# A change to a kernel

A Trainium2 kernel in raw Bass for eight cores. Each change is traced through the code before it is run; then its result is given, and at the end why.

## The inputs

From the reference program:

~~~python
D_MODEL = 1024
BATCH = 2
SEQ = 8192
DEPTH = 2
MIX_WIDTH = D_MODEL
HEAD_DIM = 64
ATTN_HEADS = 8
ATTN_KV_HEADS = 2
ATTN_REP = ATTN_HEADS // ATTN_KV_HEADS
ATTN_WIDTH = ATTN_HEADS * HEAD_DIM
KV_WIDTH = ATTN_KV_HEADS * HEAD_DIM
WINDOW = 128
BLOCK = 128
ATTN_SCALE = HEAD_DIM ** -0.5
GMLP_HEADS = 4
GMLP_WIDTH = GMLP_HEADS * HEAD_DIM
CHUNK = 128
POOL_GROUPS = 4
POOL_GROUP_DIM = 64
POOL_WIDTH = POOL_GROUPS * POOL_GROUP_DIM
POOL_WINDOWS = (2, 4, 8, 16)
IN_WIDTH = ATTN_WIDTH + 2 * KV_WIDTH + 2 * GMLP_WIDTH + POOL_WIDTH
D_FF = 2816
EPS = 1e-6
kernel_name = "hybrid_macaron_swa_gmlp_pool"
def setup_inputs(seed: int = 0) -> dict:
    key = jax.random.key(seed)
    ks = jax.random.split(key, 24)
    f32 = jnp.float32
    def nrm(k, shape, scale):
        return jax.random.normal(k, shape, f32) * scale
    def gain(k, shape):
        return 1.0 + 0.02 * jax.random.normal(k, shape, f32)
    return {
        "x": jax.random.normal(ks[0], (BATCH, SEQ, D_MODEL), f32),
        "ffn1_norm": gain(ks[1], (DEPTH, D_MODEL)),
        "ffn1_w_gate": nrm(ks[2], (DEPTH, D_MODEL, D_FF), D_MODEL ** -0.5),
        "ffn1_w_up": nrm(ks[3], (DEPTH, D_MODEL, D_FF), D_MODEL ** -0.5),
        "ffn1_w_down": nrm(ks[4], (DEPTH, D_FF, D_MODEL), D_FF ** -0.5),
        "mix_norm": gain(ks[5], (DEPTH, D_MODEL)),
        "w_in": nrm(ks[6], (DEPTH, D_MODEL, IN_WIDTH), D_MODEL ** -0.5),
        "attn_sinks": nrm(ks[7], (DEPTH, ATTN_HEADS), 0.5),
        "gmlp_v_norm": gain(ks[8], (DEPTH, GMLP_WIDTH)),
        "gmlp_w_s": nrm(ks[9], (DEPTH, GMLP_HEADS, CHUNK, CHUNK), CHUNK ** -0.5),
        "gmlp_b": gain(ks[10], (DEPTH, GMLP_HEADS, CHUNK)),
        "pool_w": nrm(ks[11], (DEPTH, POOL_GROUPS, POOL_GROUP_DIM, POOL_GROUP_DIM), POOL_GROUP_DIM ** -0.5),
        "pool_scale": gain(ks[12], (DEPTH, POOL_WIDTH)),
        "w_out": nrm(ks[13], (DEPTH, MIX_WIDTH, D_MODEL), MIX_WIDTH ** -0.5),
        "ffn2_norm": gain(ks[14], (DEPTH, D_MODEL)),
        "ffn2_w_gate": nrm(ks[15], (DEPTH, D_MODEL, D_FF), D_MODEL ** -0.5),
        "ffn2_w_up": nrm(ks[16], (DEPTH, D_MODEL, D_FF), D_MODEL ** -0.5),
        "ffn2_w_down": nrm(ks[17], (DEPTH, D_FF, D_MODEL), D_FF ** -0.5),
        "final_norm": gain(ks[18], (D_MODEL,)),
    }
~~~

## The kernel

This version passes the check below. Parts that the changes do not touch are left out, as marked.

~~~python
import contextlib
import numpy as np
import concourse.bass as bass
import concourse.mybir as mybir
from concourse.bass_utils import run_bass_kernel_spmd
F32 = mybir.dt.float32
BF16 = mybir.dt.bfloat16
AF = mybir.ActivationFunctionType
ALU = mybir.AluOpType
AX = mybir.AxisListType
ENGS = ("pe", "act", "dve", "pool", "sp")
D = 1024
DFF = 2816
NFC = DFF // 128
DEPTH = 2
SEQ = 8192
BATCH = 2
NCORES = 8
OWN = 2048
HALO = 256
T = OWN + HALO
NB = T // 128
OWNB = HALO // 128
SPLIT = 9
HT = 9 * 128
MXB = 3
MXT = MXB * 128
EPS = 1e-6
QUARTERS = [6, 6, 5, 5]
NCV = 78
HEAD_PERM = [0, 4, 1, 5, 2, 6, 3, 7]
MASKV = -1.0e30
NFRONT = 6
FILLS = 2
SKEW = 2
NWS = 4
NMS = 2
TABLE = {"silu": 18, "tanh": 0, "exp": 0, "gelu": 11, "sqrt": 3}
HAS_TANH = (0, 11, 18)
class Res:
    __slots__ = ("writer", "readers")
    def __init__(self):
        self.writer = None
        self.readers = []
class Handle:
    __slots__ = ("pool", "i", "res", "users", "left", "order")
    def __init__(self, pool):
        self.pool = pool
        self.i = None
        self.res = Res()
        self.users = []
        self.left = 0
class BufPool:
    def __init__(self, n, exclusive=False):
        self.n = n
        self.exclusive = exclusive
        self.cur = [None] * n
        self.sems = None
        self.queue = []
        self.turn = 0
    def new(self):
        return Handle(self)
class Task:
    __slots__ = ("id", "eng", "instrs", "deps", "dur", "cls", "sem", "opens", "handles", "func",
                 "start", "fin", "idx", "val", "nleft", "outs", "nbytes", "lag", "xpose")
class Prog:
    def __init__(self, nc):
        self.nc = nc
        self.tasks = []
        self.n_dma_sem = 0
        self.cls = 1
    def new_dma_sem(self):
        self.n_dma_sem += 1
        return self.n_dma_sem - 1
    def add(self, eng, instrs, dur, rd=(), wr=(), func=None, sem=None, nbytes=0, cls=None, lag=0.0, xpose=False, after=()):
        t = Task()
        t.id = len(self.tasks)
        t.eng, t.instrs, t.dur, t.func, t.sem, t.nbytes = eng, list(instrs), dur, func, sem, nbytes
        t.cls = self.cls if cls is None else cls
        t.lag = lag
        t.xpose = xpose
        t.opens, t.handles = [], []
        deps = set()
        def plain(x, write):
            if isinstance(x, Handle):
                if not x.users:
                    t.opens.append(x)
                    x.order = len(x.pool.queue)
                    x.pool.queue.append(x)
                if t not in x.users:
                    x.users.append(t)
                    t.handles.append(x)
                write = write or x.pool.exclusive
                x = x.res
            if write:
                if x.writer is not None:
                    deps.add(x.writer)
                deps.update(x.readers)
                x.writer = t
                x.readers = []
            else:
                if x.writer is not None:
                    deps.add(x.writer)
                x.readers.append(t)
        for x in rd:
            plain(x, False)
        for x in wr:
            plain(x, True)
        deps.update(after)
        deps.discard(t)
        t.deps = deps
        t.outs = []
        t.start = t.fin = None
        self.tasks.append(t)
        return t
    def schedule(self):
        for t in self.tasks:
            t.nleft = len(t.deps)
            for d in t.deps:
                d.outs.append(t)
# ... lines 121 to 159 left out
        while left:
            pick = None
            for e in ENGS:
                cand = None
                fe = free[e]
                for t in avail[e]:
# ... lines 166 to 169 left out
                    if e in ("pe", "sp"):
                        key = (s, t.cls, t.id)
                    else:
                        key = (s, r, t.id)
# ... lines 174 to 203 left out
            dur = t.dur
            if e == "act" and t.func is not None:
                ok = table in HAS_TANH if t.func == "tanh" else table == TABLE[t.func]
                if not ok:
                    dur += 1.35
                    table = TABLE[t.func]
            t.start = s
            free[e] = s + dur
# ... lines 212 to 235 left out
    def emit(self, finals):
# ... lines 237 to 265 left out
        with contextlib.ExitStack() as st:
            esem = {e: st.enter_context(nc.semaphore("s_" + e)) for e in ENGS if e != "sp"}
            dsem = [st.enter_context(nc.semaphore("d%d" % i)) for i in range(self.n_dma_sem)]
# ... lines 269 to 284 left out
            def _(e):
                run("pe", e)
            @block.scalar
            def _(e):
                run("act", e)
            @block.vector
            def _(e):
                run("dve", e)
            @block.gpsimd
            def _(e):
                run("pool", e)
            @block.sync
            def _(e):
                run("sp", e)
                for t in finals:
                    e.wait_ge(dsem[t.sem], t.val)
def split_tiles(b0, b1, mx=MXB):
    n = b1 - b0
    k = -(-n // mx)
    base, rem = divmod(n, k)
    out = []
    b = b0
    for i in range(k):
        s = base + (1 if i < rem else 0)
        out.append((b, b + s))
        b += s
    return out
def t_mm(*ns):
    return sum(max(n / 2400.0 + 0.0025, 0.056) for n in ns)
def t_act(n, ap=0):
    return 0.19 + 0.093 * ap + n / 1200.0
def t_dve(n):
    return 0.15 + n / 960.0
def t_pool(n):
    return 0.19 + n * 0.0017
def build_program():
    nc = bass.Bass("TRN2", target_bir_lowering=False)
    def din(name, shape):
        return nc.dram_tensor(name, list(shape), F32, kind="ExternalInput").ap()
# ... lines 324 to 335 left out
    out_d = nc.dram_tensor("out", [128, OWN // 128, 8, 128], F32, kind="ExternalOutput").ap()
    with contextlib.ExitStack() as st:
        def sb(name, shape, dt):
            return st.enter_context(nc.sbuf_tensor("s_" + name, list(shape), dt))
        X = sb("X", [128, NB, 8, 128], F32)
        H = sb("H", [128, 8, T], BF16)
        aT = sb("aT", [128, max(QUARTERS), HT], BF16)
        FW = sb("FW", [128, NWS, 2048], BF16)
        MW = sb("MW", [128, NMS, 2048], BF16)
        QT = sb("QT", [128, 4, HT], BF16)
        KP = sb("KP", [128, 2, HT + 128], BF16)
        VP = sb("VP", [128, 10, 2, 128], BF16)
        GUT = sb("GUT", [128, 2, HT], BF16)
        GVN = sb("GVN", [128, 9, 256], BF16)
        PTt = sb("PTt", [128, 1, 16 + MXT], F32)
        dT = sb("dT", [128, 1, MXT], BF16)
        carry = sb("carry", [128, 2, 16], F32)
        Eb = sb("Eb", [128, 2, 2, 256], F32)
        Pm = sb("Pm", [128, 2, 512], BF16)
        PTs = sb("PTs", [128, 8, 4, 128], BF16)
        tgb = sb("tgb", [128, 3, 256], F32)
        stm = sb("stm", [128, 2, MXT], F32)
        sqb = sb("sqb", [128, 2, 2, MXT], BF16)
        accb = sb("accb", [128, 2, MXT], F32)
        smb = sb("smb", [128, 4, 16], F32)
        gst = sb("gst", [128, 16], F32)
        t16 = sb("t16", [128, 16], F32)
        cvec = sb("cvec", [128, NCV], F32)
        nsink = sb("nsink", [128, 16], F32)
        poolc = sb("poolc", [128, 32], F32)
        vng = sb("vng", [128, 256], F32)
        WT = sb("WT", [128, 512], BF16)
        biasB = sb("biasB", [128, 256], F32)
        BD = sb("BD", [128, 256], BF16)
        masks = sb("masks", [128, 512], BF16)
        onesm = sb("onesm", [128, 128], BF16)
        epsc = sb("epsc", [128, 2], F32)
        PS = st.enter_context(nc.psum_tensor("PS", [128, 8, 512], F32))
        P = Prog(nc)
        pF = BufPool(4, exclusive=True)
        pG = BufPool(4, exclusive=True)
        pFW = BufPool(NWS)
        pFW.sems = [P.new_dma_sem() for _ in range(NWS)]
        pMW = BufPool(NMS)
        pMW.sems = [P.new_dma_sem() for _ in range(NMS)]
        pst = BufPool(2)
        psq = BufPool(2)
        pacc = BufPool(1)
        pE = BufPool(2)
        pPm = BufPool(2)
        pPm.sems = [P.new_dma_sem() for _ in range(2)]
        pPTs = BufPool(8)
        ptg = BufPool(3)
        psm = BufPool(4)
        def fb(h):
            return PS[:, h.i, :]
        def gb(h):
            return PS[:, 4 + h.i, :]
        rX = [[Res() for _ in range(8)] for _ in range(NB)]
        rH = [[Res() for _ in range(8)] for _ in range(NB)]
        rA = {}
        rQ, rGU, rKP, rVP, rGV = {}, {}, {}, {}, {}
        rPT = [Res()] * 2
        rdT = [Res()] * 2
        rcar, rgst, rt16 = Res(), Res(), Res()
        def rs(d, *keys):
            out = []
            for k in keys:
                if k not in d:
                    d[k] = Res()
                out.append(d[k])
            return out
        rc, rcb, rks, rcv, reps, rvng, rbias, rWT, rBD, rmk = [Res() for _ in range(10)]
        def I(name, *a, **kw):
            return lambda e: getattr(e, name)(*a, **kw)
        def mm(out, lhsT, rhs, start, stop):
            return lambda e: e.matmul(out(), lhsT=lhsT(), rhs=rhs(), start=start, stop=stop)
        def xs(a0, a1, k):
            return X[:, a0:a1, k, :]
        def tv(ap):
            return ap.rearrange("p (b t) -> p b t", t=128)
        tiles0 = split_tiles(0, SPLIT) + split_tiles(SPLIT, NB)
        loads = []
        xsem = [P.new_dma_sem() for _ in tiles0]
        def load_x(i, k0, k1, after=()):
            b0, b1 = tiles0[i]
            return P.add("sp", [I("dma_start", out=X[:, b0:b1, k0:k1, :], in_=xT_d[:, b0:b1, k0:k1, :])], 0.1,
                         wr=[rX[b][k] for b in range(b0, b1) for k in range(k0, k1)],
                         sem=xsem[i] if k0 == 0 else P.new_dma_sem(), nbytes=512 * (b1 - b0) * 128 * (k1 - k0) * 0.6, after=after)
        P.add("dve", [I("memset", epsc[:, 0:1], EPS)], 0.2, wr=[reps])
        P.add("sp", [I("dma_start", out=cvec[:], in_=cvec_d)], 0.1, wr=[rcv], sem=P.new_dma_sem(), nbytes=40000)
        x0 = [load_x(0, 0, 4), load_x(0, 4, 8)]
        xa = [load_x(i, 0, 8) for i in (1, 2)]
        P.add("dve", [I("memset", onesm[:], 1.0 / D)], 0.2, wr=[rks])
        P.add("act", [lambda e: e.activation(out=epsc[:, 1:2], in_=epsc[:, 0:1], func=AF.Sqrt)], 0.25, rd=[reps], wr=[Res()], func="sqrt", cls=0)
        gate = {1: x0, 2: xa[0:1], 3: xa[1:2]}
        def rest(w3):
            P.add("sp", [
                I("dma_start", out=poolc[:], in_=poolc_d),
            ], 0.1, rd=[rcv], wr=[rc], sem=P.new_dma_sem(), nbytes=20000, after=[w3])
            for i in range(3, len(tiles0)):
                load_x(i, 0, 8, after=[w3])
        def consts_layer(l):
            after = [t for t in P.tasks if t.sem == "ring"][7:8] if l == 0 else []
            P.add("sp", [I("dma_start", out=vng[:], in_=vng_d[:, l * 256:(l + 1) * 256])], 0.1, wr=[rvng], sem=P.new_dma_sem(), nbytes=131072, after=after)
            P.add("sp", [I("dma_start", out=biasB[:], in_=biasB_d[:, l * 256:(l + 1) * 256])], 0.1, wr=[rbias], sem=P.new_dma_sem(), nbytes=131072, after=after)
            P.add("pool", [I("dma_start", out=WT[:], in_=wsT_d[:, l * 512:(l + 1) * 512])], 1.0, wr=[rWT], sem=P.new_dma_sem(), nbytes=131072, after=after)
            P.add("pool", [I("dma_start", out=BD[:], in_=poolbd_d[:, l * 256:(l + 1) * 256])], 1.0, wr=[rBD], sem=P.new_dma_sem(), nbytes=65536, after=after)
            P.add("pool", [lambda e: e.affine_select(out=WT[:].rearrange("p (a i) -> p a i", i=128), in_=WT[:].rearrange("p (a i) -> p a i", i=128),
                                                     pattern=[[0, 4], [1, 128]], compare_op=ALU.is_ge, fill=0.0, base=0, channel_multiplier=-1)],
                  2.0, wr=[rWT])
            if l == 0:
                P.add("pool", [I("dma_start", out=masks[:], in_=masks_d)], 1.0, wr=[rmk], sem=P.new_dma_sem(), nbytes=131072, after=after)
                P.add("dve", [I("tensor_scalar", out=nsink[:], in0=cvec[:, 62:78], scalar1=-1.0, scalar2=None, op0=ALU.mult)],
                      0.2, rd=[rcv], wr=[rcb])
                P.add("dve", [I("memset", KP[64:128, 0, :], 0.0), I("memset", KP[0:64, 1, :], 0.0),
                              I("memset", VP[:, :, 0, 64:128], 0.0), I("memset", VP[:, :, 1, 0:64], 0.0)], 3.0, wr=[rcb])
        def cv(col, n=1):
            return cvec[:, col:col + n]
        def norm_tile(b0, b1, gcol, dst, dres, cls=0, direct=False):
            t0, t1 = b0 * 128, b1 * 128
            NT = t1 - t0
            def square(i):
                q = psq.new()
                P.add("act", [lambda e, : e.activation(out=sqb[:, q.i, :, 0:NT].rearrange("p k (b t) -> p b k t", t=128),
                                                                in_=X[:, b0:b1, 2 * i:2 * i + 2, :], func=AF.Square)],
                      t_act(2 * NT), rd=[rX[b][k] for b in range(b0, b1) for k in (2 * i, 2 * i + 1)], wr=[q], cls=cls)
                return q
            def lane(ap):
                return ap[:, :, 0:NT]
            if direct:
                h = pG.new()
                for i in range(4):
                    q = square(i)
                    P.add("pe", [mm(lambda: gb(h)[:, 0:NT], lambda: onesm[:], lambda q=q, j=j: sqb[:, q.i, j, 0:NT],
                                    i == 0 and j == 0, i == 3 and j == 1) for j in range(2)],
                          t_mm(NT, NT), rd=[q, rks], wr=[h], cls=cls)
            else:
                ac = pacc.new()
                q0 = square(0)
                q1 = square(1)
                P.add("pool", [lambda e: e.tensor_tensor(out=lane(accb), in0=lane(sqb[:, q0.i, :, :]), in1=lane(sqb[:, q1.i, :, :]), op=ALU.add)],
                      t_pool(2 * NT), rd=[q0, q1], wr=[ac], cls=cls)
                for i in (2, 3):
                    q = square(i)
                    P.add("pool", [lambda e, q=q: e.tensor_tensor(out=lane(accb), in0=lane(accb), in1=lane(sqb[:, q.i, :, :]), op=ALU.add)],
                          t_pool(2 * NT), rd=[q], wr=[ac], cls=cls)
                r = psq.new()
                P.add("pool", [lambda e: e.tensor_tensor(out=sqb[:, r.i, 0, 0:NT], in0=accb[:, 0, 0:NT], in1=accb[:, 1, 0:NT], op=ALU.add)],
                      t_pool(NT), rd=[ac], wr=[r], cls=cls)
                h = pG.new()
                P.add("pe", [mm(lambda: gb(h)[:, 0:NT], lambda: onesm[:], lambda: sqb[:, r.i, 0, 0:NT], True, True)],
                      t_mm(NT), rd=[r, rks], wr=[h], cls=cls)
            P.add("act", [lambda e: e.activation(out=gb(h)[:, 0:NT], in_=gb(h)[:, 0:NT], func=AF.Sqrt, bias=epsc[:, 0:1], scale=1.0)],
                  t_act(NT, 1), rd=[reps], wr=[h], func="sqrt", cls=cls)
            P.add("dve", [lambda e: e.reciprocal(out=gb(h)[:, 0:NT], in_=gb(h)[:, 0:NT])], 0.15 + NT / 160.0, wr=[h], cls=cls)
            for k in range(8):
                P.add("dve", [lambda e, k=k: e.scalar_tensor_tensor(out=dst(k), in0=xs(b0, b1, k), scalar=cv(gcol + k),
                                                                     in1=tv(gb(h)[:, 0:NT]), op0=ALU.mult, op1=ALU.mult)],
                      t_dve(NT), rd=[h, rcv] + [rX[b][k] for b in range(b0, b1)], wr=dres(k), cls=cls)
        def norm_half(b0, b1, gcol, direct=False):
            for (a0, a1) in split_tiles(b0, b1):
                norm_tile(a0, a1, gcol, lambda k, a0=a0, a1=a1: tv(H[:, k, a0 * 128:a1 * 128]),
                          lambda k, a0=a0, a1=a1: [rH[b][k] for b in range(a0, a1)], direct=direct)
        def ffn(fid, hb0, b0, b1, mode, tail=None):
            tl = split_tiles(b0, b1)
            def gate_up(w, j, a0, a1):
                t0, t1 = a0 * 128, a1 * 128
                NT = t1 - t0
                l0, l1 = t0 - hb0 * 128, t1 - hb0 * 128
                hres = [rH[b][k] for b in range(a0, a1) for k in range(8)]
                g, u = pF.new(), pF.new()
                def proj(ps, o):
                    P.add("pe", [mm(lambda: fb(ps)[:, 0:NT], lambda k=k: FW[:, w.i, o + k * 128:o + (k + 1) * 128],
                                    lambda k=k: H[:, k, t0:t1], k == 0, k == 7) for k in range(8)],
                          t_mm(*[NT] * 8), rd=[w] + hres, wr=[ps])
                proj(g, 0)
                proj(u, 1024)
                s = pst.new()
                ra = rs(rA, *[(j, b - hb0) for b in range(a0, a1)])
                if mode == "silu":
                    P.add("act", [lambda e: e.activation(out=stm[:, s.i, 0:NT], in_=fb(g)[:, 0:NT], func=AF.Silu)],
                          t_act(NT), rd=[g], wr=[s], func="silu")
                else:
                    P.add("act", [lambda e: e.activation(out=stm[:, s.i, 0:NT], in_=fb(g)[:, 0:NT], func=AF.Tanh, scale=0.5)],
                          t_act(NT), rd=[g], wr=[s], func="tanh")
                    P.add("dve", [lambda e: e.scalar_tensor_tensor(
                        out=stm[:, s.i, 0:NT], in0=stm[:, s.i, 0:NT], scalar=1.0, in1=fb(g)[:, 0:NT],
                        op0=ALU.add, op1=ALU.mult)], t_dve(NT), rd=[g], wr=[s])
                P.add("dve", [lambda e: e.tensor_tensor(
                    out=aT[:, j, l0:l1], in0=stm[:, s.i, 0:NT], in1=fb(u)[:, 0:NT], op=ALU.mult)],
                    t_dve(NT), rd=[s, u], wr=ra)
            def down(w, d, G, a0, a1):
                t0, t1 = a0 * 128, a1 * 128
                NT = t1 - t0
                l0, l1 = t0 - hb0 * 128, t1 - hb0 * 128
                o = pF.new()
                w0 = (d % 2) * G * 128
                P.add("pe", [mm(lambda: fb(o)[:, 0:NT], lambda j=j: FW[:, w.i, w0 + j * 128:w0 + (j + 1) * 128],
                                lambda j=j: aT[:, j, l0:l1], j == 0, j == G - 1) for j in range(G)],
                      t_mm(*[NT] * G), rd=[w] + rs(rA, *[(j, b - hb0) for j in range(G) for b in range(a0, a1)]), wr=[o])
                P.add("dve", [lambda e: e.scalar_tensor_tensor(
                    out=xs(a0, a1, d), in0=tv(fb(o)[:, 0:NT]), scalar=0.5 if mode == "silu" else 0.25,
                    in1=xs(a0, a1, d), op0=ALU.mult, op1=ALU.add)],
                    t_dve(NT), rd=[o], wr=[rX[b][d] for b in range(a0, a1)])
            def load_gu(c):
                w = pFW.new()
                first = fid == 0 and hb0 == 0
                t = P.add("pool", [lambda e: e.dma_start(out=FW[:, w.i, :], in_=wgu_d[fid, c])], 1.0,
                          wr=[w], sem="ring", nbytes=128 * 4096, lag=0.5, after=gate.get(c, ()) if first else ())
                if first and c == 3:
                    rest(t)
                return w
            def load_dn(d, c0, G):
                w = pFW.new()
                P.add("pool", [lambda e: e.dma_start(
                    out=FW[:, w.i, 0:2 * G * 128].rearrange("p (d n) -> p d n", d=2),
                    in_=wdn_d[fid, d:d + 2, :, c0 * 128:(c0 + G) * 128].rearrange("d p n -> p d n"))], 1.0,
                    wr=[w], sem="ring", nbytes=128 * G * 512, lag=0.5)
                return w
            c0 = 0
            for G in QUARTERS:
                for j in range(G):
                    w = load_gu(c0 + j)
                    for (a0, a1) in tl:
                        gate_up(w, j, a0, a1)
                if tail and c0 + G == NFC:
                    ws = [load_dn(d, c0, G) for d in range(0, 8, 2)]
                    for (a0, a1) in tail:
                        for d in range(8):
                            down(ws[d // 2], d, G, a0, a1)
                        final([(a0, a1)], True)
                    return
                for d in range(8):
                    if d % 2 == 0:
                        w = load_dn(d, c0, G)
                    for (a0, a1) in tl:
                        down(w, d, G, a0, a1)
                c0 += G
        def mixer(l, zb0, zb1, ob0, base, first):
            P.cls = 0
            tl = split_tiles(zb0, zb1)
            def hr(a0, a1):
                return [rH[b][k] for b in range(a0, a1) for k in range(8)]
            def yr(b, m0, m1):
                return [rH[b][k] for k in range(m0, m1)]
            def load(src):
                w = pMW.new()
                t0 = [t for t in P.tasks if t.sem == "ring"][3:4]
                P.add("pool", [lambda e: e.dma_start(out=MW[:, w.i, :], in_=src)], 1.0,
                      wr=[w], sem="ring", nbytes=128 * 4096, lag=0.3, after=t0)
                return w
            def zmm(w, o, a0, x0, a1):
                g = pG.new()
                N = a1 * 128 - x0
                P.add("pe", [mm(lambda: gb(g)[:, 0:N], lambda k=k: MW[:, w.i, o + k * 128:o + (k + 1) * 128],
                                lambda k=k: H[:, k, x0:a1 * 128], k == 0, k == 7) for k in range(8)],
                      t_mm(*[N] * 8), rd=[w] + hr(a0, a1), wr=[g])
                return g, N
            def k_tile(w, a0, a1):
                g, N = zmm(w, 0, a0, a0 * 128, a1)
                x0, x1 = (a0 - base) * 128, (a1 - base) * 128
                P.add("act", [lambda e, hh=hh: e.activation(out=KP[hh * 64:(hh + 1) * 64, hh, x0:x1],
                                                            in_=gb(g)[hh * 64:(hh + 1) * 64, 0:N], func=AF.Copy) for hh in range(2)],
                      2 * t_act(N), rd=[g, rcb], wr=rs(rKP, *range(a0 - base, a1 - base)))
            def v_block(w, b):
                g = pG.new()
                P.add("pe", [mm(lambda: gb(g)[:, 0:128], lambda k=k: H[:, k, b * 128:(b + 1) * 128],
                                lambda k=k: MW[:, w.i, 1024 + k * 128:1024 + (k + 1) * 128], k == 0, k == 7) for k in range(8)],
                      t_mm(*[128] * 8), rd=[w] + hr(b, b + 1), wr=[g])
                P.add("dve", [lambda e, hh=hh: e.tensor_copy(out=VP[:, b - base, hh, hh * 64:(hh + 1) * 64],
                                                             in_=gb(g)[:, hh * 64:(hh + 1) * 64]) for hh in range(2)],
                      2 * t_dve(64), rd=[g, rcb], wr=rs(rVP, b - base))
            def q_tile(w, o, c, a0, a1):
                g, N = zmm(w, o, a0, a0 * 128, a1)
                x0, x1 = (a0 - ob0) * 128, (a1 - ob0) * 128
                P.add("act", [lambda e: e.activation(out=QT[:, c, x0:x1], in_=gb(g)[:, 0:N], func=AF.Copy, scale=0.125)],
                      t_act(N), rd=[g, rcb], wr=rs(rQ, *[(c, b - base) for b in range(a0, a1)]))
            def u_tile(w, i, a0, a1):
                g, N = zmm(w, i * 1024, a0, a0 * 128, a1)
                x0, x1 = (a0 - ob0) * 128, (a1 - ob0) * 128
                P.add("act", [lambda e: e.activation(out=GUT[:, i, x0:x1], in_=gb(g)[:, 0:N], func=AF.Gelu_apprx_tanh)],
                      t_act(N), rd=[g], wr=rs(rGU, *[(i, b - base) for b in range(a0, a1)]), func="gelu")
            def gv_tile(w, a0, a1):
                nb = a1 - a0
                gls = [ptg.new() for _ in range(nb)]
                def one(i, b, gl):
                    g = pG.new()
                    P.add("pe", [mm(lambda: gb(g)[:, 0:256], lambda k=k: H[:, k, b * 128:(b + 1) * 128],
                                    lambda k=k: MW[:, w.i, k * 256:(k + 1) * 256], k == 0, k == 7) for k in range(8)],
                          t_mm(*[256] * 8), rd=[w] + hr(b, b + 1), wr=[g])
                    P.add("act", [lambda e: e.activation(out=tgb[:, gl.i, :], in_=gb(g)[:, 0:256], func=AF.Gelu_apprx_tanh)],
                          t_act(256), rd=[g], wr=[gl], func="gelu")
                    P.add("act", [lambda e: e.activation(out=gb(g)[:, 256:512], in_=tgb[:, gl.i, :], func=AF.Square,
                                                         accum_out=gst[:, i:i + 1])],
                          t_act(256) + 0.1, rd=[gl], wr=[rgst, g])
                def nrm(i, b, gl):
                    P.add("dve", [lambda e: e.scalar_tensor_tensor(
                        out=GVN[:, b - ob0, :], in0=tgb[:, gl.i, :], scalar=gst[:, 8 + i:9 + i], in1=vng[:],
                        op0=ALU.mult, op1=ALU.mult)], t_dve(256) * 1.2, rd=[rgst, gl, rvng], wr=rs(rGV, b - ob0))
                for i in range(nb):
                    one(i, a0 + i, gls[i])
                P.add("act", [lambda e: e.activation(out=gst[:, 4:4 + nb], in_=gst[:, 0:nb], func=AF.Sqrt, bias=epsc[:, 0:1], scale=1.0 / 256)],
                      t_act(3, 1), rd=[reps], wr=[rgst], func="sqrt")
                P.add("dve", [lambda e: e.reciprocal(out=gst[:, 8:8 + nb], in_=gst[:, 4:4 + nb])], 0.18, wr=[rgst])
                for i in range(nb):
                    nrm(i, a0 + i, gls[i])
            def pool_tile(z, c, a0, a1):
                o0 = max(a0, ob0)
                t0 = a0 * 128
                NT = (a1 - a0) * 128
                x0 = max(o0 * 128 - 32, t0)
                off = x0 - t0
                U = 16 + NT
                ulo = 16 + (o0 - a0) * 128
                no = NT - (o0 - a0) * 128
                tp = t_pool(no + 12)
                g, N = z
                if a0 > zb0 or not first:
                    P.add("pool", [lambda e: e.tensor_copy(out=PTt[:, 0, 0:16], in_=carry[:, c, :])], 0.25, rd=[rcar], wr=[rPT[c]])
                P.add("act", [lambda e: e.activation(out=PTt[:, 0, 16 + off:16 + off + N], in_=gb(g)[:, 0:N], func=AF.Copy)],
                      t_act(N), rd=[g], wr=[rPT[c]])
                P.add("pool", [lambda e: e.tensor_copy(out=carry[:, c, :], in_=PTt[:, 0, NT:NT + 16])], 0.25, rd=[rPT[c]], wr=[rcar])
                SA, SB = pE.new(), pE.new()
                def ev(h):
                    return Eb[:, h.i, :, :].rearrange("p i k -> p (i k)")
                lo = ulo - 14
                P.add("pool", [lambda e: e.tensor_tensor(out=ev(SA)[:, lo:U], in0=PTt[:, 0, lo:U], in1=PTt[:, 0, lo - 1:U - 1], op=ALU.add)],
                      tp, rd=[rPT[c]], wr=[SA, SB])
                def padd(o, i, lo, sh):
                    P.add("pool", [lambda e: e.tensor_tensor(out=ev(o)[:, lo:U], in0=ev(i)[:, lo:U], in1=ev(i)[:, lo - sh:U - sh], op=ALU.add)],
                          tp, rd=[i], wr=[o])
                padd(SB, SA, ulo - 12, 2)
                if c == 1:
                    padd(SA, SB, ulo - 8, 4)
                    padd(SB, SA, ulo, 8)
                def diff(p0, p1, S):
                    P.add("dve", [lambda e: e.scalar_tensor_tensor(
                        out=dT[p0:p1, 0, ulo - 16:NT], in0=ev(S)[p0:p1, ulo:U],
                        scalar=cvec[p0:p1, 60 + c:61 + c], in1=PTt[p0:p1, 0, ulo:U], op0=ALU.mult, op1=ALU.subtract)],
                          t_dve(no) * 1.3, rd=[S, rPT[c], rc], wr=[rdT[c]])
                    if o0 <= OWNB < a1:
                        u0 = 16 + (OWNB - a0) * 128
                        P.add("dve", [lambda e: e.tensor_tensor(
                            out=t16[p0:p1, :], in0=ev(S)[p0:p1, u0:u0 + 16],
                            in1=poolc[p0:p1, c * 16:(c + 1) * 16], op=ALU.mult)], 0.2, rd=[S, rc], wr=[rt16])
                        P.add("dve", [lambda e: e.tensor_tensor(out=dT[p0:p1, 0, u0 - 16:u0], in0=t16[p0:p1, :],
                                                                in1=PTt[p0:p1, 0, u0:u0 + 16], op=ALU.subtract)], 0.2, rd=[rt16, rPT[c]], wr=[rdT[c]])
                diff(0, 64, SA)
                diff(64, 128, SB)
                P.add("pe", [mm(lambda: gb(g)[:, 0:no], lambda: BD[:, c * 128:(c + 1) * 128],
                                lambda: dT[:, 0, ulo - 16:NT], True, True)], t_mm(no), rd=[rdT[c], rBD], wr=[g])
                P.add("act", [lambda e: e.activation(out=H[:, 6 + c, o0 * 128:a1 * 128], in_=gb(g)[:, 0:no],
                                                     func=AF.Copy, scale=cv(56 + l * 2 + c))],
                      t_act(no, 1), rd=[g, rc], wr=[r for b in range(o0, a1) for r in yr(b, 6 + c, 7 + c)])
            def unit(b, ty, gi, pt):
                mk = masks[:, 256:512] if b == OWNB else masks[:, 0:256]
                q0, q1 = (b - ob0) * 128, (b - ob0 + 1) * 128
                k0, k1 = (b - base - 1) * 128, (b - base + 1) * 128
                s, E, pm, sm = pG.new(), pE.new(), pPm.new(), psm.new()
                def S3():
                    return gb(s).rearrange("p (i k) -> p i k", i=2)
                def sv(a, n=2):
                    return smb[:, sm.i, a:a + n]
                sc = l * 8 + gi * 4 + ty * 2
                P.add("pe", [mm(lambda i=i: gb(s)[:, i * 256:(i + 1) * 256], lambda i=i: QT[:, 2 * gi + i, q0:q1],
                                lambda: KP[:, ty, k0:k1], True, True) for i in range(2)],
                      t_mm(256, 256), rd=rs(rQ, (2 * gi, b - base), (2 * gi + 1, b - base)) + rs(rKP, b - base - 1, b - base), wr=[s])
                P.add("dve", [lambda e: e.tensor_tensor(out=S3(), in0=S3(), in1=mk.unsqueeze(1).broadcast_to([128, 2, 256]), op=ALU.add)],
                      t_dve(512), rd=[rmk], wr=[s])
                P.add("dve", [lambda e: e.tensor_reduce(out=sv(0), in_=S3(), axis=AX.X, op=ALU.max, negate=True)],
                      t_dve(512), rd=[s], wr=[sm])
                P.add("dve", [lambda e: e.tensor_tensor(out=sv(2), in0=sv(0), in1=nsink[:, sc:sc + 2], op=ALU.min)],
                      0.1, rd=[rcb], wr=[sm])
                P.add("dve", [lambda e: e.tensor_tensor(out=sv(4), in0=sv(2), in1=nsink[:, sc:sc + 2], op=ALU.subtract)],
                      0.1, rd=[rcb], wr=[sm])
                P.add("act", [lambda e, i=i: e.activation(out=Eb[:, E.i, i, :], in_=gb(s)[:, i * 256:(i + 1) * 256], func=AF.Exp,
                                                          bias=sv(2 + i, 1), scale=1.0, accum_out=sv(6 + i, 1)) for i in range(2)]
                      + [lambda e: e.activation(out=sv(8), in_=sv(4), func=AF.Exp)],
                      2 * (t_act(256, 1) + 0.1) + 0.25, rd=[s], wr=[E, sm], func="exp")
                P.add("dve", [lambda e: e.tensor_tensor(out=sv(10), in0=sv(6), in1=sv(8), op=ALU.add)], 0.1, wr=[sm])
                P.add("dve", [lambda e: e.reciprocal(out=sv(12), in_=sv(10))], 0.18, wr=[sm])
                P.add("pool", [lambda e: e.tensor_tensor(out=Pm[:, pm.i, :].rearrange("p (k i j) -> p i k j", k=2, i=2),
                                                         in0=Eb[:, E.i, :, :].rearrange("p i (k j) -> p i k j", k=2),
                                                         in1=sv(12).unsqueeze(2).unsqueeze(3).broadcast_to([128, 2, 2, 128]), op=ALU.mult)],
                      t_pool(512), rd=[E, sm], wr=[pm])
                P.add("sp", [lambda e: e.dma_start_transpose(out=PTs[:, pt.i, :, :], in_=Pm[:, pm.i, :])], 1.2,
                      rd=[pm], wr=[pt], sem=pm, xpose=True)
            def pv(b, gi, pts, o):
                P.add("pe", [mm(lambda: gb(o)[:, gi * 256:(gi + 1) * 256], lambda ty=ty, kb=kb: VP[:, b - base - 1 + kb, ty, :],
                                lambda ty=ty, kb=kb: PTs[:, pts[ty].i, 2 * kb:2 * kb + 2, :].rearrange("p i q -> p (i q)"),
                                ty == 0 and kb == 0, ty == 1 and kb == 1) for ty in range(2) for kb in range(2)],
                      t_mm(*[256] * 4), rd=pts + rs(rVP, b - base - 1, b - base), wr=[o], lag=3.0)
                if gi == 1:
                    P.add("act", [lambda e: e.activation(out=H[:, 0:4, b * 128:(b + 1) * 128],
                                                         in_=gb(o).rearrange("p (c q) -> p c q", c=4), func=AF.Copy)],
                          t_act(512), rd=[o], wr=yr(b, 0, 4))
                    gmlp(b)
            def gmlp(b):
                q0, q1 = (b - ob0) * 128, (b - ob0 + 1) * 128
                g, tg = pG.new(), ptg.new()
                P.add("pe", [mm(lambda h=h: gb(g)[:, h * 128:(h + 1) * 128], lambda h=h: GVN[:, b - ob0, (h // 2) * 128:(h // 2 + 1) * 128],
                                lambda h=h: WT[:, h * 128:(h + 1) * 128], True, True) for h in range(4)],
                      t_mm(*[128] * 4), rd=rs(rGV, b - ob0) + [rWT], wr=[g])
                def bias(hh):
                    P.add("dve", [lambda e: e.tensor_tensor(
                        out=tgb[hh * 64:(hh + 1) * 64, tg.i, :].rearrange("p (c q) -> p c q", c=2),
                        in0=gb(g)[hh * 64:(hh + 1) * 64, :].rearrange("p (c h q) -> p c h q", c=2, h=2)[:, :, hh, :],
                        in1=biasB[hh * 64:(hh + 1) * 64, :].rearrange("p (c q) -> p c q", c=2), op=ALU.add)],
                          t_dve(256), rd=[g, rbias], wr=[tg])
                bias(0)
                bias(1)
                P.add("pool", [lambda e: e.tensor_tensor(out=H[:, 4:6, b * 128:(b + 1) * 128], in0=tgb[:, tg.i, :].rearrange("p (c q) -> p c q", c=2),
                                                         in1=GUT[:, 0:2, q0:q1], op=ALU.mult)],
                      t_pool(256), rd=[tg] + rs(rGU, (0, b - base), (1, b - base)), wr=yr(b, 4, 6))
            def wout(w, d, a0, a1):
                t0, t1 = a0 * 128, a1 * 128
                NT = t1 - t0
                g = pG.new()
                w0 = (d % 2) * 1024
                P.add("pe", [mm(lambda: gb(g)[:, 0:NT], lambda m=m: MW[:, w.i, w0 + m * 128:w0 + (m + 1) * 128],
                                lambda m=m: H[:, m, t0:t1], m == 0, m == 7) for m in range(8)],
                      t_mm(*[NT] * 8), rd=[w] + hr(a0, a1), wr=[g])
                P.add("dve", [lambda e: e.tensor_tensor(out=xs(a0, a1, d), in0=tv(gb(g)[:, 0:NT]), in1=xs(a0, a1, d), op=ALU.add)],
                      t_dve(NT), rd=[g], wr=[rX[b][d] for b in range(a0, a1)])
            norm_half(zb0, zb1, l * 24 + 8)
# ... lines 762 to 817 left out
            for d in range(8):
                if d % 2 == 0:
                    w = load(wout_d[l, d // 2])
                for (a0, a1) in split_tiles(ob0, zb1):
                    wout(w, d, a0, a1)
            P.cls = 1
        finals = []
        def final(tl, direct=False):
            for (a0, a1) in tl:
                t0, t1 = a0 * 128, a1 * 128
                norm_tile(a0, a1, 48, lambda k, a0=a0, a1=a1: xs(a0, a1, k), lambda k, a0=a0, a1=a1: [rX[b][k] for b in range(a0, a1)], cls=0, direct=direct)
                for k in range(0, 8, 4):
                    finals.append(P.add("sp", [I("dma_start", out=out_d[:, a0 - OWNB:a1 - OWNB, k:k + 4, :], in_=X[:, a0:a1, k:k + 4, :])], 0.1,
                                        rd=[rX[b][j] for b in range(a0, a1) for j in range(k, k + 4)], sem=P.new_dma_sem(),
                                        nbytes=2048 * (t1 - t0)))
        for l in range(DEPTH):
            norm_half(l, SPLIT, l * 24, direct=l == 0)
            ffn(2 * l, 0, l, SPLIT, "silu")
            consts_layer(l)
            norm_half(SPLIT, NB, l * 24)
            ffn(2 * l, SPLIT, SPLIT, NB, "tanh")
            mixer(l, l, SPLIT, l + 1, l, True)
            norm_half(l + 1, SPLIT, l * 24 + 16)
            ffn(2 * l + 1, 0, l + 1, SPLIT, "tanh")
            mixer(l, SPLIT, NB, SPLIT, SPLIT - 1, False)
            norm_half(SPLIT, NB, l * 24 + 16)
            if l == DEPTH - 1:
                final(split_tiles(OWNB, SPLIT))
            ffn(2 * l + 1, SPLIT, SPLIT, NB, "silu", [(9, 12), (12, 15), (15, 17), (17, 18)] if l == DEPTH - 1 else None)
        P.schedule()
        P.emit(finals)
# ... lines 849 to 851 left out
def _prep_shared(inp):
    f = np.float32
    sh = {}
    def stack(a, b):
        return np.stack([inp[a][0], inp[b][0], inp[a][1], inp[b][1]]).astype(f)
# ... lines 857 to 865 left out
    def piece(l, cols):
        n = len(cols)
        return w_in[l][:, cols].reshape(8, 128, n).transpose(1, 0, 2).reshape(128, 8 * n)
# ... lines 869 to 901 left out
    sh["wsT"] = np.ascontiguousarray(ws.transpose(3, 0, 1, 2).reshape(128, DEPTH * 4 * 128))
    gb = np.asarray(inp["gmlp_b"], dtype=f)
    bB = np.zeros((128, DEPTH, 2, 128), dtype=f)
    for l in range(DEPTH):
        for h in range(4):
            pr, hh = h // 2, h % 2
            bB[hh * 64:(hh + 1) * 64, l, pr, :] = gb[l, h][None, :]
    sh["biasB"] = bB.reshape(128, DEPTH * 256)
    pw = np.asarray(inp["pool_w"], dtype=f)
# ... lines 911 to 946 left out
_NC_CACHE = {}
# ... lines 948 to 966 left out
~~~

## The check

Each version is built for the chip and then run in the instruction-level simulator with its race detector on. The run must end, and the outputs must be finite and agree with the reference within bounds. A version can fail by a data race, a semaphore race, a deadlock, NaN or inf, wrong values, a read of memory that it has not written, or a refusal by the build. The simulator fills memory that was never written with NaN and refuses most reads of bytes that still belong to an earlier tile.

## Change 1, to the kernel above

~~~diff
--- before.py
+++ after.py
@@ -35,7 +35,7 @@
 SKEW = 2
 NWS = 4
 NMS = 2
-TABLE = {"silu": 18, "tanh": 0, "exp": 0, "gelu": 11, "sqrt": 3}
+TABLE = {"silu": 18, "tanh": 0, "exp": 0, "gelu": 11, "ln": 6}
 HAS_TANH = (0, 11, 18)
 class Res:
     __slots__ = ("writer", "readers")
@@ -427,7 +427,7 @@
         x0 = [load_x(0, 0, 4), load_x(0, 4, 8)]
         xa = [load_x(i, 0, 8) for i in (1, 2)]
         P.add("dve", [I("memset", onesm[:], 1.0 / D)], 0.2, wr=[rks])
-        P.add("act", [lambda e: e.activation(out=epsc[:, 1:2], in_=epsc[:, 0:1], func=AF.Sqrt)], 0.25, rd=[reps], wr=[Res()], func="sqrt", cls=0)
+        P.add("act", [lambda e: e.activation(out=epsc[:, 1:2], in_=epsc[:, 0:1], func=AF.Ln)], 0.25, rd=[reps], wr=[Res()], func="ln", cls=0)
         gate = {1: x0, 2: xa[0:1], 3: xa[1:2]}
         def rest(w3):
             P.add("sp", [
@@ -486,9 +486,10 @@
                 h = pG.new()
                 P.add("pe", [mm(lambda: gb(h)[:, 0:NT], lambda: onesm[:], lambda: sqb[:, r.i, 0, 0:NT], True, True)],
                       t_mm(NT), rd=[r, rks], wr=[h], cls=cls)
-            P.add("act", [lambda e: e.activation(out=gb(h)[:, 0:NT], in_=gb(h)[:, 0:NT], func=AF.Sqrt, bias=epsc[:, 0:1], scale=1.0)],
-                  t_act(NT, 1), rd=[reps], wr=[h], func="sqrt", cls=cls)
-            P.add("dve", [lambda e: e.reciprocal(out=gb(h)[:, 0:NT], in_=gb(h)[:, 0:NT])], 0.15 + NT / 160.0, wr=[h], cls=cls)
+            P.add("act", [lambda e: e.activation(out=gb(h)[:, 0:NT], in_=gb(h)[:, 0:NT], func=AF.Ln, bias=epsc[:, 0:1], scale=1.0)],
+                  t_act(NT, 1), rd=[reps], wr=[h], func="ln", cls=cls)
+            P.add("act", [lambda e: e.activation(out=gb(h)[:, 0:NT], in_=gb(h)[:, 0:NT], func=AF.Exp, scale=-0.5)],
+                  t_act(NT), wr=[h], func="ln", cls=cls)
             for k in range(8):
                 P.add("dve", [lambda e, k=k: e.scalar_tensor_tensor(out=dst(k), in0=xs(b0, b1, k), scalar=cv(gcol + k),
                                                                      in1=tv(gb(h)[:, 0:NT]), op0=ALU.mult, op1=ALU.mult)],
@@ -635,9 +636,10 @@
                         op0=ALU.mult, op1=ALU.mult)], t_dve(256) * 1.2, rd=[rgst, gl, rvng], wr=rs(rGV, b - ob0))
                 for i in range(nb):
                     one(i, a0 + i, gls[i])
-                P.add("act", [lambda e: e.activation(out=gst[:, 4:4 + nb], in_=gst[:, 0:nb], func=AF.Sqrt, bias=epsc[:, 0:1], scale=1.0 / 256)],
-                      t_act(3, 1), rd=[reps], wr=[rgst], func="sqrt")
-                P.add("dve", [lambda e: e.reciprocal(out=gst[:, 8:8 + nb], in_=gst[:, 4:4 + nb])], 0.18, wr=[rgst])
+                P.add("act", [lambda e: e.activation(out=gst[:, 4:4 + nb], in_=gst[:, 0:nb], func=AF.Ln, bias=epsc[:, 0:1], scale=1.0 / 256)],
+                      t_act(3, 1), rd=[reps], wr=[rgst], func="ln")
+                P.add("act", [lambda e: e.activation(out=gst[:, 8:8 + nb], in_=gst[:, 4:4 + nb], func=AF.Exp, scale=-0.5)],
+                      t_act(3), wr=[rgst], func="ln")
                 for i in range(nb):
                     nrm(i, a0 + i, gls[i])
             def pool_tile(z, c, a0, a1):
~~~

### Trace

1. Hunks in order.
 - `TABLE`: entry `"sqrt": 3` becomes `"ln": 6`. `HAS_TANH = (0, 11, 18)` is unchanged.
 - The warm-up on ACT: `AF.Sqrt` from `epsc[:, 0:1]` to `epsc[:, 1:2]` becomes `AF.Ln`, with `func="ln"`.
 - `norm_tile`: the ACT Sqrt in place on `gb(h)` (PSUM bank 4 + h.i) becomes Ln. The DVE `reciprocal` becomes an ACT Exp with `scale=-0.5`, also in place.
 - `gv_tile`: `gst[:, 4:4 + nb]` gets Ln instead of Sqrt. `gst[:, 8:8 + nb]` gets an ACT Exp instead of the DVE reciprocal.
 No tile, slot pool, shape or DMA semaphore is added.

2. `TABLE` lookups. Does any task still carry `func="sqrt"`, so that `table == TABLE[t.func]` raises a KeyError? The printed uses of that string were the warm-up, `norm_tile` and `gv_tile`, and all three are replaced. The other printed func values are silu, tanh, gelu, exp and ln, and each is a key. The Copy and Square tasks have `func=None`, which `t.func is not None` skips. Among the printed lines no stale key remains.

3. Table 6 in the cost model. With table 6 active, a tanh task finds 6 outside `HAS_TANH` and adds 1.35, setting the table to 0. An exp task compares 6 with 0 and reloads as well. These are time estimates, so they can reorder ACT tasks but do not alter the dependencies that `add` records. The new Exp tasks carry `func="ln"`, so they count as no switch after Ln. The Trainium skill's ScalarE page names a set with both exp and ln, `natural_log_exp_and_others`, and says that the compiler back end normally places the needed load. Whether index 6 is that set, and whether emit uses the number, rests on left-out lines.

4. Warm-up. `P.add("dve", [I("memset", epsc[:, 0:1], EPS)] ... wr=[reps])` precedes it, and the task has `rd=[reps]`, so the input is written first. Ln(1e-6) is about -13.8, which is finite. Column 1 has no printed reader: all printed bias operands taken from `epsc` use `epsc[:, 0:1]`. The result matters to no output.

5. `norm_tile` ordering. `h` comes from `pG`, which is exclusive. Take the non-direct path: the PE task has `wr=[h]`, and Ln has `rd=[reps], wr=[h]`. In `add`, `plain(h, True)` puts the PE task in the deps of Ln, then makes Ln the writer. Exp has `wr=[h]`, so its deps hold Ln. The first of the eight DVE tasks has `rd=[h, ...]`; exclusive turns this into a write, so it depends on Exp, and k = 1 depends on k = 0, up to k = 7. The chain is PE, ACT, ACT, DVE, with one edge for each link.

6. Is the new ACT-to-ACT edge protected? Formerly Sqrt to reciprocal crossed engines; now a read follows a write on the same engine. The Trainium skill warns, on the VectorE page, that program order on an engine does not make a result visible and reports a stale ScalarE accumulator output too. So a wait is required, and run and emit, which would place it, are left out. The edge itself is recorded in `t.deps`. The kernel already has edges of this kind: in `one`, ACT writes `tgb[:, gl.i, :]` under `wr=[gl]` and the next ACT task reads it under `rd=[gl]`; the Sqrt then read `gst[:, 0:nb]` just accumulated by ACT. The generic Task path makes no printed distinction for the new edge. Crucially, Ln and Exp are two separate `P.add` calls, not two instructions in one task, so no edge is hidden inside a task.

7. Slot of `h`. Could another tile take the bank between Ln and Exp? `x.users.append(t)` runs for Exp since it names `h`, so Exp is a user alongside PE, Ln and the eight multiplies: 11 users in the non-direct path, the same count as with reciprocal. The lambda reads `h.i` late, like its neighbours. In the direct path four PE tasks come first, chained through `wr=[h]`, and the last has stop set (`i == 3 and j == 1`), so Ln comes after the whole sum. No change of bank lifetime is seen.

8. Can the move to ACT create a slot cycle? The reciprocal opened no handle and Exp opens none; `x.order` per pool therefore stays as before for every handle. Task ids also stay, because one task replaces one. Only the engine, the duration and `func` differ. The scheduler picks among `avail` tasks by start time, so an unready Exp does not block ACT in its list. The dependency graph that `add` builds keeps the same shape. The allocation lines themselves are left out, and nothing printed closes a cycle.

9. Values in `norm_tile`. `onesm` is 1/1024, so `gb(h)` holds the mean square on all 128 partitions. Ln(ms + 1e-6), then exp(-0.5 · ln) is 1/sqrt(ms + 1e-6). For ms = 1 this is about 1. If a halo block were all zero, Ln gives -13.8 and Exp gives e^6.9, about 1000, the same as 1/sqrt(1e-6), and the product with X = 0 is 0. The argument is a sum of non-negative squares plus a positive epsilon, so Ln never meets zero or a negative number. NaN is closed by `bias=epsc[:, 0:1]`.

10. Precision and legality. ACT may read and write PSUM in fp32, and PS is F32, so the 4-byte rule holds. For NT = 384 the columns 0 to 383 stay inside one bank of 512. An immediate scale with no bias on Exp is already used by `activation(out=sv(8), in_=sv(4), func=AF.Exp)`. The Trainium skill measures exp errors up to 165 ULP, about 2e-5 relative, and H is BF16 with steps near 4e-3. The final norm writes fp32 X, where such an error remains small beside the bf16 matmuls. An absolute error in Ln is halved by the scale. The skill gives no bound for Ln.

11. `gv_tile`. With nb = 3, `one` accumulates `gst[:, 0:1]`, `1:2`, `2:3`, each with `wr=[rgst, g]`. Ln reads 0:3 and writes 4:7 with `wr=[rgst]`; Exp reads 4:7 and writes 8:11 with `wr=[rgst]`; `nrm` reads `gst[:, 8 + i:9 + i]` with `rd=[rgst]`. Every step is an edge on `rgst`. The last columns written are 8 to 10 of 16, so none collide. The next tile's first accumulate writes `rgst` and depends on all three `nrm` readers, so columns 8 to 10 are not rewritten early. With nb = 1 the columns are 0, 4 and 8.
 Scale: Ln(sum/256 + eps), as before, then the inverse root. The formula matches.

12. DVE neighbours. Removing reciprocal leaves the multiplies next to any DVE task, each waiting on its own deps through `h` or `rgst`. No raw wait is attached to the removed lines, since waits come from deps.

13. Weighing. No printed line gives a fault. The riskiest new access is Exp reading the bank that Ln has just written on the same engine; `wr=[h]` on both tasks records that edge. What remains open is the use of table number 6 and of same-engine deps in left-out emit and run. The forecast is that the version passes, with the norms unchanged within tolerance.

Verdict before the run: it passes the check (chance of passing: 86 in 100).

### Result

The version passed the check. It also gave the right result on a Trainium2 chip.

## Why change 1 passed

A near version failed with a data race:

~~~text
RaceCondition: Single-core race (core 0)
READ(PS) without proper synchronization with prior op WRITE(PS) which is Activation instruction #6, but this READ is only synchronized with Activation instructions through #5.
Prior Instruction I-18608 : ACT Activation out=[dt.float32@PS_set+2048:[[4096, 128], [1, 384]]] in=[dt.float32@PS_set+2048:[[4096, 128], [1, 384]], dt.float32@s_epsc_set:[[2, 128], [1, 1]], 1, 0] func=ActivationFunctionType.Ln 
Current Instruction I-18609 : ACT Activation out=[dt.float32@PS_set+2048:[[4096, 128], [1, 384]]] in=[dt.float32@PS_set+2048:[[4096, 128], [1, 384]], 0, -0.5, 0] func=ActivationFunctionType.Exp  update:S[s_act]++1
~~~

From that version to this one:

~~~diff
--- before.py
+++ after.py
@@ -487,7 +487,8 @@
                 P.add("pe", [mm(lambda: gb(h)[:, 0:NT], lambda: onesm[:], lambda: sqb[:, r.i, 0, 0:NT], True, True)],
                       t_mm(NT), rd=[r, rks], wr=[h], cls=cls)
-            P.add("act", [lambda e: e.activation(out=gb(h)[:, 0:NT], in_=gb(h)[:, 0:NT], func=AF.Ln, bias=epsc[:, 0:1], scale=1.0),
-                          lambda e: e.activation(out=gb(h)[:, 0:NT], in_=gb(h)[:, 0:NT], func=AF.Exp, scale=-0.5)],
-                  2 * t_act(NT, 1), rd=[reps], wr=[h], func="ln", cls=cls)
+            P.add("act", [lambda e: e.activation(out=gb(h)[:, 0:NT], in_=gb(h)[:, 0:NT], func=AF.Ln, bias=epsc[:, 0:1], scale=1.0)],
+                  t_act(NT, 1), rd=[reps], wr=[h], func="ln", cls=cls)
+            P.add("act", [lambda e: e.activation(out=gb(h)[:, 0:NT], in_=gb(h)[:, 0:NT], func=AF.Exp, scale=-0.5)],
+                  t_act(NT), wr=[h], func="ln", cls=cls)
             for k in range(8):
                 P.add("dve", [lambda e, k=k: e.scalar_tensor_tensor(out=dst(k), in0=xs(b0, b1, k), scalar=cv(gcol + k),
@@ -636,7 +637,8 @@
                 for i in range(nb):
                     one(i, a0 + i, gls[i])
-                P.add("act", [lambda e: e.activation(out=gst[:, 4:4 + nb], in_=gst[:, 0:nb], func=AF.Ln, bias=epsc[:, 0:1], scale=1.0 / 256),
-                              lambda e: e.activation(out=gst[:, 8:8 + nb], in_=gst[:, 4:4 + nb], func=AF.Exp, scale=-0.5)],
-                      2 * t_act(3, 1), rd=[reps], wr=[rgst], func="ln")
+                P.add("act", [lambda e: e.activation(out=gst[:, 4:4 + nb], in_=gst[:, 0:nb], func=AF.Ln, bias=epsc[:, 0:1], scale=1.0 / 256)],
+                      t_act(3, 1), rd=[reps], wr=[rgst], func="ln")
+                P.add("act", [lambda e: e.activation(out=gst[:, 8:8 + nb], in_=gst[:, 4:4 + nb], func=AF.Exp, scale=-0.5)],
+                      t_act(3), wr=[rgst], func="ln")
                 for i in range(nb):
                     nrm(i, a0 + i, gls[i])
~~~

The likeliest break is Exp reading what Ln has just written on the same engine, in place in `gb(h)`. This version makes them two `P.add` calls, each with `wr=[h]`. In `add`, `if x.writer is not None: deps.add(x.writer)` gives Exp a dependency on Ln. `gv_tile` does the same through `wr=[rgst]`.

The near version put both lambdas into one task's list. `add` builds dependencies only between tasks, so nothing recorded the inner one. The message names that pair: I-18608 (Ln) writes 384 columns at `PS_set+2048`, I-18609 (Exp) reads them, and the read is synchronized "only … through #5" while Ln is #6. Of the two, only I-18609 shows an `s_act` update, which fits one increment at a task's end; emit is left out. Offset 2048 is 4 × 512, bank 4, so `h.i` is 0.

The deciding rule comes from the message: on ACT, a same-engine read after write needs a synchronization. The Trainium skill agrees in the VectorE page's warning on same-engine reads. In the kernel before the change, Sqrt and reciprocal were already separate tasks on two engines. In the printed ACT and DVE lists kept in one task there, such as `exp` in `unit`, no instruction reads another's output: `sv(8)` comes from `sv(4)`. The near version's `gst` list has the same fault by its code; the message does not reach it (not run).

The trace in hindsight. The forecast was right. Steps 5 and 6 decided it: the first counts one edge per link, and the second says that "no edge is hidden inside a task", which is the very difference from the near version. Step 11 does the same for `rgst`.

One detail is false: step 10 cites `activation(out=sv(8), in_=sv(4), func=AF.Exp)` for an immediate scale, but that line gives no scale. A printed case of an immediate scale without a bias is `func=AF.Tanh, scale=0.5` in `gate_up`, so the verdict does not change. The 11 users, the bank bounds, columns 8 to 10 and exp(6.9) near 1000 recount correctly.

Steps 3, 6 and 8 rested partly on left-out lines: the use of table 6, the waits placed by emit, and slot allocation. The simulator pass settles that these raised no fault under the check, and the chip result settles that the needed tables and waits served there. The error of Ln, for which step 10 found no bound, stayed within tolerance.

To carry over. When an operation pair moves from two engines to one in a scheduler that tracks dependencies per task, check that the producer and the consumer are separate tasks naming the same resource. Instructions listed inside one task should not read each other's output.
